# A change to a kernel

A Trainium2 kernel in raw Bass. Each change is traced through the code before it is run; then its result is given, and at the end why.

## The inputs

From the reference program:

~~~python
D_MODEL = 1024
BATCH = 1
SEQ = 256
DEPTH = 1
N_MEM = 256
HEAD_DIM = 64
FOX_HEADS = D_MODEL // HEAD_DIM
FOX_W = FOX_HEADS * HEAD_DIM
SB_HEADS = D_MODEL // HEAD_DIM
SB_W = SB_HEADS * HEAD_DIM
LRU_W = D_MODEL
LRU_BLOCKS = D_MODEL // HEAD_DIM
LRU_BW = LRU_W // LRU_BLOCKS
LRU_CONV = 4
LRU_C = 8.0
MEM_HEADS = 4
MEM_HD = D_MODEL // MEM_HEADS
MEM_W = MEM_HEADS * MEM_HD
N_BRANCH = 4
BRANCH_W = D_MODEL
D_FF = ((8 * D_MODEL // 3 + 255) // 256) * 256
FFN_CONV = 3
Q_BLOCK = 128
EPS = 1e-6
N_IN = 3 * FOX_W + FOX_HEADS + 2 * LRU_W + 3 * SB_W + MEM_W + N_BRANCH * D_MODEL
DEPTH_2 = 2
GRID_W = 64
CTX_LEN = 256
BRANCH_W_2 = 512
NA_HEADS = 8
NA_DH = BRANCH_W_2 // NA_HEADS
NA_WIN_R = 8
NA_WIN_C = 16
DA_HEADS = 4
DA_DH = 64
DA_VD = 2 * DA_DH
DA_QK = DA_HEADS * 2 * DA_DH
GM_GROUPS = 4
GM_CHUNK = 128
GM_GW = BRANCH_W_2 // GM_GROUPS
N_BRANCH_2 = 3
N_EXPERTS = 16
EC_CAPACITY = 2
EXPERT_FF = 1024
ROPE_THETA = 10000.0
ROPE_AXIS = DA_DH // 2
N_MOD = 6
def setup_inputs(seed=0):
    out = dict(first_inputs(seed))
    for name, value in second_inputs(seed + 1).items():
        if name != "x":
            out[name + "_2"] = value
    return out
def setup_inputs(seed=0):
    import zlib
    import numpy as np
    out = dict(_drawn_inputs(seed))
    spreads = {}
    factors = {'attn_norm_g': 5.416,
     'mem_norm_g': 8.0,
     'fox_q_norm_g': 8.0,
     'fox_k_norm_g': 8.0,
     'lru_conv_b': 4.619,
     'lru_b_a': 21.411,
     'lru_b_x': 8.0,
     'mem_q_norm_g': 8.0,
     'mem_k_norm_g': 8.0,
     'b_gate': 8.0,
     'ffn_norm_g': 4.198,
     'ffn_conv_b': 8.0,
     'g_norm1_2': 3.32,
     'g_norm2_2': 4.277,
     'na_rpb_2': 25.742,
     'da_lam_q1_2': 7.172,
     'da_lam_k1_2': 8.0,
     'da_lam_q2_2': 5.335,
     'da_lam_k2_2': 43.196,
     'da_subln_g_2': 25.078,
     'gm_ln_g_2': 5.86,
     'gm_ln_b_2': 8.0,
     'gm_b_s_2': 3.535}
    for name, (base, spread) in spreads.items():
        noise = np.random.default_rng([zlib.crc32(name.encode()), seed]).standard_normal(out[name].shape)
        drawn = base * np.exp(spread * noise) if base else spread * noise
        out[name] = jnp.asarray(drawn.astype(out[name].dtype))
    for name, factor in factors.items():
        out[name] = (out[name] * factor).astype(out[name].dtype)
    return out
~~~

## The kernel

This version passes the check below. Parts that the changes do not touch are left out, as marked.

~~~python
import math
from contextlib import ExitStack
import numpy as np
import concourse.bass as bass
from concourse import mybir
F32 = mybir.dt.float32
F32R = mybir.dt.float32r
ACT = mybir.ActivationFunctionType
ALU = mybir.AluOpType
AX = mybir.AxisListType
P = 128
D = 1024
DC = D // P
T = 256
# ... lines 15 to 19 left out
LAYERS = 2
BW = 512
BC = BW // P
# ... lines 23 to 25 left out
MODC = 6 * DC
# ... lines 27 to 35 left out
NB = 8
# ... lines 37 to 40 left out
CONSTS = {}
# ... lines 42 to 76 left out
PIECES = STREAM_WORDS // PIECE
# ... lines 78 to 83 stand in the diff
RAW[PIECES:] = PAST
# ... lines 85 to 87 left out
def _mark():
    at = 22 * 4
    def steps(part, slots, split):
        nonlocal at
        for slot in slots:
            at += split
            if ada_step(part, slot):
                RAW[at:at + 2] = ADA
# ... lines 96 to 102 stand in the diff
        if layer == 0:
# ... lines 104 to 110 left out
def _block_places(layer):
    oldest = EXPERTS_AT[layer] // 2 % R
    pairs = [f"ring{((oldest + 1) // 2 + j) % 3}" for j in range(3)]
# ... lines 114 to 132 left out
def _mark_low():
    split = np.array(SPLIT_AT)
# ... lines 135 to 141 stand in the diff
    def __init__(self, who):
        self.who = who
# ... lines 144 to 155 left out
    def base(self, kind):
        return self.rounds.get(kind, 0)
    def add(self, kind, n):
        self.rounds[kind] = self.base(kind) + n
    def piece_use(self, piece, k=0, unit=1, period=4):
        v = unit * (piece // period + k)
        return v if self.i is None else v + self.i * (unit * (self.pieces_per // period))
    def split_use(self, piece, k=0):
# ... lines 164 to 172 left out
    def set_ring(self, banks):
        while len(self.places) < self.g:
            self.place(len(self.places))
        assert len(self.places) == self.g, (self.who, len(self.places), self.g)
        self.ring, self.turn = list(banks), 0
# ... lines 178 to 185 left out
    def bank(self, g=None):
        return self.place(self.g if g is None else g)[0]
    def bank_use(self, k=0, g=None):
        v = self.place(self.g if g is None else g)[1] + k
        return v if self.i is None else v + self.i * self.banks_per
# ... lines 191 to 196 left out
def build(nc, a, out):
    ctx = ExitStack()
    with ctx:
        sb = lambda name, shape: ctx.enter_context(nc.sbuf_tensor(name, shape, F32))
        sem = lambda name: ctx.enter_context(nc.semaphore(name))
        extra = sb("extra", [P, BLOCK])
        with ExitStack() as place:
            ring = place.enter_context(nc.sbuf_tensor("ring", [P, R, WORDS], F32))
# ... lines 205 to 224 left out
        ps = ctx.enter_context(nc.psum_tensor("ps", [P, 8, 512], F32))
        def cst(name):
            lo, hi = CONSTS[name]
            return const[:, lo:hi]
        def p1(name, c=0, n=1):
            lo = PAR1[name][0] + c
            return par[:, lo:lo + n]
        def p2(name, c=0, n=1):
            lo = PAR2[name][0] + c
# ... lines 234 to 239 left out
        def wk(at, *shape):
            n = int(np.prod(shape))
            v = WK[:, at:at + n]
            if len(shape) == 1:
                return v
            names = "abcd"[:len(shape)]
            return v.rearrange(f"p ({' '.join(names)}) -> p {' '.join(names)}",
                               **{x: s for x, s in zip(names[1:], shape[1:])})
# ... lines 248 to 254 left out
        bank_free = [sem(f"bank_free{b}") for b in range(NB)]
# ... lines 256 to 300 left out
        y_hi = sem("y_hi")
        y_lo = sem("y_lo")
# ... lines 303 to 343 left out
        placed = sem("placed")
# ... lines 345 to 350 stand in the diff
            def __init__(self, eng, sem):
                self.eng, self.sem, self.n, self.i, self.per = eng, sem, 0, None, 0
            def __call__(self, ins):
                ins.then_inc(self.sem, 1)
                self.n += 1
                self.eng.wait_ge(self.sem, self.n if self.i is None else self.n + self.i * self.per)
# ... lines 357 to 365 left out
        def split_hi(act, cur):
# ... lines 367 to 372 left out
            nc.scalar.activation(piece_hi[:, no % 4, :], ring[:, slot, at:at + PIECE], ACT.Copy).then_inc(hi_done[no % 4], 1)
# ... lines 374 to 404 left out
        def next_piece(eng, cur, n=1):
# ... lines 406 to 469 left out
        def bank_parts(pe, cur, parts, turn=False):
# ... lines 471 to 482 left out
        def read_bank(eng, cur, mine, op, piece=False):
            b = cur.bank()
            if mine:
                eng.wait_ge(bank_full[b], cur.bank_use(1))
                if piece:
                    eng.sem_inc(piece_used[cur.p % 4], 1)
                op(ps[:, b, :]).then_inc(bank_free[b], 1)
            cur.g += 1
            if piece:
                next_piece(eng, cur)
        def skip_fm(eng, cur, banks, kc=DC):
            for j in range(banks):
                read_bank(eng, cur, False, None, piece=(kc == DC or j % 2 == 1))
        def fm_banks(pe, cur, moving, n, banks, kc=DC, ready=None):
            for c in range(banks):
                b = cur.bank()
                if cur.taken_before():
                    pe.wait_ge(bank_free[b], cur.bank_use())
                for k in range(kc):
                    block = c * kc + k
                    if block % 8 == 0:
                        hi, lo = piece_of(pe, cur)
                    if ready and c == 0:
                        ready(k)
                    at = slice(block % 8 * P, (block % 8 + 1) * P)
                    last = three(ps[:, b, 0:n], (hi[:, at], lo[:, at]), moving(k), k == 0, k == kc - 1)
                    if block % 8 == 7 and k < kc - 1:
                        last.then_inc(piece_used[(cur.p - 1) % 4], 1)
                last.then_inc(bank_full[b], 1)
                cur.g += 1
        def in_a(c0=0):
            return lambda n: lambda k: (AH[:, k, c0:c0 + n], AL[:, k, c0:c0 + n])
        def tm_piece(pe, cur, t0, tt, j):
            banks = [cur.bank(cur.g + m) for m in range(tt)]
            hi, lo = piece_of(pe, cur)
# ... lines 518 to 534 left out
        def copies(eng, who, cur, dst, banks, n, scale=1.0, func=None, tm=False, first=0, passed=0):
# ... lines 536 to 538 left out
                def op(bank, j=j):
                    to, src = dst(j), bank[:, 0:n]
                    if len(to.shape) == 3:
                        src = src.rearrange("p (a t) -> p a t", a=to.shape[1])
                    if who == "act":
                        return nc.scalar.activation(to, src, func or ACT.Copy, scale=scale)
                    return nc.vector.tensor_scalar(to, src, scale, None, ALU.mult)
                mine = who == "act" if func or j % 2 == 0 else who == "dve"
                read_bank(eng, cur, mine, op, piece=not tm or j == first + banks - 1)
        def split_x_act(act, cur, groups):
            for src_, hi in groups:
                nc.scalar.activation(hi, src_, ACT.Copy).then_inc(x_hi, 1)
            cur.add("x", len(groups))
        def split_x_dve(dve, cur, groups):
            for n, (src_, hi, lo) in enumerate(groups):
                dve.wait_ge(x_hi, cur.base("x") + n + 1)
                nc.vector.tensor_tensor(lo, src_, f32(hi), ALU.subtract).then_inc(x_lo, 1)
# ... lines 556 to 560 left out
        def skip_banks(cur, n):
            cur.g += n
# ... lines 563 to 583 left out
        def att_pe(pe, cur, at, also=lambda slot: None, idle_n=(0, 0)):
            nk, n, per = at["nk"], at["n"], at["per"]
            kc = nk // P
            base, cbase = cur.base("att"), cur.base("att_c")
            chunks = att_chunks(at)
            def scores(r):
                if at["bias"]:
                    pe.wait_ge(att_read, CREDIT + cur.base("att_b") + r - (nk == T))
                else:
                    pe.wait_ge(att_exp, CREDIT + base + r - (nk == T))
                dst = scores_of(r, nk)
                for qt in range(2):
                    for a in range(2):
                        pairs = at["qk"](r, a, qt)
                        for j, (l, m) in enumerate(pairs):
                            last = nc.tensor.matmul(dst[:, a, qt, :], l, m, start=(j == 0),
                                                    stop=(j == len(pairs) - 1))
                last.then_inc(att_scores, 1)
# ... lines 602 to 608 stand in the diff
                pe.wait_ge(att_probs, CREDIT + base + r + 1)
                col = 0
# ... lines 611 to 618 left out
            def product(r):
                pe.wait_ge(att_saved, CREDIT + base + r)
                pe.wait_ge(att_copied, CREDIT + cbase + (r + 1) * len(chunks))
                parts = at["pv"](r)
                width = at["heads_beside"]
# ... lines 624 to 630 stand in the diff
            if nk == T:
# ... lines 632 to 653 left out
        def att_act(act, cur, steps, at, also=lambda slot: None):
            nk, n, per = at["nk"], at["n"], at["per"]
            kc = nk // P
            base, cbase = cur.base("att"), cur.base("att_c")
            chunks = att_chunks(at)
            def exps(r):
                act.wait_ge(att_nmax, CREDIT + base + r + 1)
                t = t_of(r, nk)
                if not at["bias"]:
                    act.wait_ge(att_turned, CREDIT + cbase + (r + 1 - t_places(nk)) * len(chunks))
                for a in range(2):
                    for qt in range(2):
                        src = t[:, a, qt, :] if at["bias"] else scores_of(r, nk)[:, a, qt, :]
                        last = nc.scalar.activation(t[:, a, qt, :], src, ACT.Exp,
                                                    bias=nmax[r % 2][:, a, qt:qt + 1],
                                                    accum_out=sums_[r % 2][:, a, qt:qt + 1])
                last.then_inc(att_exp, 1)
            def copy(r, j):
# ... lines 672 to 680 left out
                nc.scalar.activation(dst, src, ACT.Copy).then_inc(att_copied, 1)
            def save(r):
# ... lines 683 to 705 left out
        def att_dve(dve, cur, steps, at, also=lambda slot: None):
            nk, n, per = at["nk"], at["n"], at["per"]
            base, cbase = cur.base("att"), cur.base("att_c")
            nch = len(att_chunks(at))
            def maxima(r):
# ... lines 711 to 716 left out
                if at["bias"]:
                    dve.wait_ge(att_turned, CREDIT + cbase + (r + 1 - t_places(nk)) * nch)
# ... lines 719 to 755 left out
        def pair_att(n, nk, q, q0, k, k0, v, v0, y, y0, per, bias=None, diff=False):
            kc = nk // P
            def qk(r, a, qt):
                h = slice(64 * a, 64 * a + 64)
                return [(q[h, r, q0 + qt * P:q0 + (qt + 1) * P], k[h, r, k0:k0 + nk])]
            def pv(r):
# ... lines 762 to 764 left out
                return [(slice(64 * a, 64 * a + 64), 0,
                         [(v[:, v0 + k_, r * P + 64 * a:r * P + 64 * a + 64], pt_all[:, a, k_, :])
# ... lines 767 to 773 stand in the diff
        Y2 = wk(10496, 3, BC, 2 * T)
        NAB = wk(16640, 4, 2, 2, T)
        K2, V2, Q2 = wk(6400, BC, 2 * T), wk(8448, 4, BW), Y2[:, 0]
# ... lines 777 to 782 stand in the diff
            for c in range(DC):
                bank_parts(pe, cur, [(P, m * P, P, [(src[:, tt, c * P:(c + 1) * P], ident)])
                                     for m, tt in enumerate(tiles)], turn=True)
        def turn_in_read(eng, who, cur, tiles, col0, behind=None):
            n = len(tiles) * P
            for c in range(DC):
                def op(bank, c=c):
                    dst = XT[:, c, col0:col0 + n]
                    if who == "act":
                        return nc.scalar.activation(dst, bank[:, 0:n], ACT.Copy)
                    return nc.vector.tensor_copy(dst, bank[:, 0:n])
# ... lines 794 to 800 left out
        def square_act(act, cur, sq, n, c, *written):
            for g in written:
                act.wait_ge(bank_free[cur.bank(g)], cur.bank_use(1, g))
# ... lines 804 to 813 left out
        def norm_sums_pe(pe, cur, sq, n):
            sq, added = sq
            b, base = cur.bank(), cur.base("norm")
            if cur.taken_before():
                pe.wait_ge(bank_free[b], cur.bank_use())
# ... lines 819 to 830 left out
        def norm_spread_pe(pe, cur, n):
            b = cur.bank()
            if cur.taken_before():
                pe.wait_ge(bank_free[b], cur.bank_use())
# ... lines 835 to 853 left out
        def main_norm_act(act, cur, steps, n, shift=None, split=True, streams=None):
# ... lines 855 to 879 left out
        def main_norm_dve(dve, cur, steps, n, gain, shift=None, split=True, streams=None, between=lambda: None):
# ... lines 881 to 912 left out
        def norm_ready(pe, cur, n, streams=None):
# ... lines 914 to 933 left out
        HEADS_OUT = wk(0, 4, D)
# ... lines 935 to 952 left out
        def head_norm_pe(pe, cur, h, pieces=0, piece=lambda j: None, between=lambda: None, late=None):
# ... lines 954 to 982 left out
        def head_norm_act(act, cur, steps, h, after_squares=lambda: None, ahead=lambda: None, between=lambda: None, late=None):
# ... lines 984 to 996 left out
        def qk_written(eng, cur, behind=0):
            for g in (cur.g - behind - 2, cur.g - behind - 1):
                eng.wait_ge(bank_free[cur.bank(g)], cur.bank_use(1, g))
        def head_norm_dve(dve, cur, steps, h, ahead=lambda: None, between=lambda: None, late=None):
# ... lines 1001 to 1022 left out
                def op(bank, c=c):
                    for x, _, cols, gain, _ in h["parts"]:
                        ins = nc.vector.scalar_tensor_tensor(x[:, c, :], x[:, c, :], gain(c), bank[:, cols.start * P:cols.stop * P],
                                                             ALU.mult, ALU.mult)
                    return ins
# ... lines 1028 to 1040 left out
        def v_pe(pe, cur, kv=0):
# ... lines 1042 to 1054 left out
        def v_read(eng, who, cur, h, passed=0):
# ... lines 1056 to 1137 left out
        def fox_act(act, cur, also):
# ... lines 1139 to 1148 left out
            for r in range(HEADS // 2):
                act.wait_ge(att_turned, CREDIT + r + 1)
                act.wait_ge(att_y, CREDIT + r)
                nc.scalar.activation(fox_pt, ps[:, 4:6, 0:TRI], ACT.Copy).then_inc(att_copied, 1)
# ... lines 1153 to 1156 left out
                nc.scalar.activation(YT[:, 0, r, :], ps[:, 4, 0:T], ACT.Copy).then_inc(att_saved, 1)
# ... lines 1158 to 1191 left out
        def mem_qk(r, a_, qt):
            c = 4 * r + 2 * a_
            return [(MQ[:, c + j, qt * P:(qt + 1) * P], MK[:, c + j, :]) for j in range(2)]
        def mem_pv(r):
            def v(k, d):
                return MV[:, 4 * k + d // 2, d % 2 * P:(d % 2 + 1) * P]
            return [(slice(0, P), (2 * a_ + d) * T, [(v(k, 4 * r + 2 * a_ + d), pt_all[:, a_, k, :])
# ... lines 1199 to 1206 stand in the diff
        SB_PT = wk(14 * SB + 2, 2, TRI)
        assert 14 * SB + 2 + 2 * TRI <= 6400
        z_ps = [ps[:, b:b + 2, 0:SB] for b in (0, 2)]
# ... lines 1210 to 1215 stand in the diff
            dst = MK if i < DC else MQ
            copies(eng, who, cur, lambda j: dst[:, j, :], 1, T, first=i % DC)
# ... lines 1218 to 1257 left out
        def sb_act(act, cur, steps):
            def betas(r):
                act.wait_ge(sb_z, CREDIT + r + 1)
                act.wait_ge(sb_w, CREDIT + r - 1)
                nc.scalar.activation(SB_B[r % 2][:, :, 0:SB - 1], z_ps[r % 2][:, :, 0:SB - 1], ACT.Sigmoid).then_inc(sb_b, 1)
                act.wait_ge(sb_e, CREDIT + r - 1)
                rest = SB_N[r % 2][:, 0:2 * SB].rearrange("p (a k) -> p a k", a=2)
                nc.scalar.activation(rest[:, :, 0:SB - 1], z_ps[r % 2][:, :, 0:SB - 1], ACT.Sigmoid, scale=-1.0).then_inc(sb_n, 1)
            def save(r):
# ... lines 1267 to 1327 left out
                    def op(bank, j=j):
                        to = VT[:, j, h * 512:(h + 1) * 512]
                        if who == "act":
                            return nc.scalar.activation(to, bank, ACT.Copy)
                        return nc.vector.tensor_copy(to, bank)
# ... lines 1333 to 1359 left out
                    def op(bank):
                        nc.scalar.activation(LR[:, i, :], bank[:, 0:T], ACT.Sigmoid, bias=p1("b_a", i))
                        return nc.scalar.activation(LI[:, i, :], bank[:, T:2 * T], ACT.Sigmoid, bias=p1("b_x", i))
# ... lines 1363 to 1381 left out
        def lru_dve(dve, cur, steps):
            flat = lambda x: x.rearrange("p a t -> p (a t)")
            for i in range(24):
# ... lines 1385 to 1409 left out
                if i < DC:
                    skip_banks(cur, 1)
# ... lines 1412 to 1418 stand in the diff
                nonlocal slot
                fm_banks(pe, cur, moving, n, 2 * DC // kc, kc)
                if ada is not None:
# ... lines 1422 to 1434 stand in the diff
        def mix_hi_act(c, n):
            nc.scalar.activation(AH[:, c, 0:n], MIXT[:, c, 0:n], ACT.Copy).then_inc(mix_hi, 1)
        def mix_lo_pool(pool, cur, n, chunks):
            for c in chunks:
                pool.wait_ge(mix_hi, cur.base("mix") + c + 1)
# ... lines 1440 to 1459 stand in the diff
                        read_bank(act, cur, False, None, piece=(kc == DC or j % 2 == 1))
                        if last and j > 0:
# ... lines 1462 to 1468 stand in the diff
                nonlocal slot
                if ada is not None:
                    ada_dve(dve, cur, ada, slot)
                slot += 1
            steps(nc.vector.memset(MIXT[:, :, 0:n], 0.0))
            dve.drain().then_inc(gate_used, 1)
            cur.add("merge", 1)
# ... lines 1476 to 1491 stand in the diff
                    dve.drain().then_inc(gate_used, 1)
            if ada is not None:
                ada_dve(dve, cur, ada, slot)
            cur.add("merge", 2 * branches)
            cur.add("y", branches)
        def out_pe(pe, cur, n):
            fm_banks(pe, cur, in_a()(n), n, DC, ready=lambda k: pe.wait_ge(mix_lo, cur.base("mix") + k + 1))
            cur.add("mix", DC)
        def out_act(act, cur, n, sq):
            g = cur.g
            act.wait_ge(bank_free[cur.bank(g - 1)], cur.bank_use(1, g - 1))
# ... lines 1503 to 1508 left out
        def out_dve(dve, cur, n, gain=None):
# ... lines 1510 to 1512 left out
                    def op(bank, c=c):
                        if gain is None:
                            return nc.vector.tensor_tensor(XT[:, c, 0:n], XT[:, c, 0:n], bank[:, 0:n], ALU.add)
                        for st in range(n // T):
                            tok = slice(st * T, (st + 1) * T)
                            ins = nc.vector.scalar_tensor_tensor(XT[:, c, tok], bank[:, tok], gain(c, st),
                                                                 XT[:, c, tok], ALU.mult, ALU.add)
                        return ins
# ... lines 1521 to 1528 left out
        def up_loop(eng, cur, tile_, steps=None, per=0):
# ... lines 1530 to 1540 left out
        def up_dve(dve, cur, steps):
            def par1(name, i):
                lo = PAR1[name][0] + i
# ... lines 1544 to 1547 left out
                    def op(bank, j=j):
                        return nc.vector.tensor_copy(FG_RAW[:, j, :], bank[:, 0:T])
# ... lines 1550 to 1567 left out
                    def op(bank, f=f):
                        return nc.vector.tensor_tensor(f, f, bank[:, 0:T], ALU.mult)
# ... lines 1570 to 1581 left out
        def down_read(eng, cur, read, behind=None):
# ... lines 1583 to 1689 left out
                def op(bank, j=j):
                    to, src = dst[:, 2 * j:2 * j + 2, cols], bank.rearrange("p (m c) -> p m c", m=2)
                    if who == "act":
                        return nc.scalar.activation(to, src, ACT.Copy)
                    return nc.vector.tensor_copy(to, src)
# ... lines 1695 to 1697 left out
        def rope_pe(pe, cur, i, piece_g):
            x, _, _ = qk3(i, T)
# ... lines 1700 to 1758 left out
        def lam_dve(dve, cur, steps, lam_init, g):
            dve.wait_ge(bank_free[cur.bank(g)], cur.bank_use(1, g))
# ... lines 1761 to 1763 left out
        def da_norm(n, lam_init):
            return head_norm([(Y2[:, 1], n, lambda c: p2("subln"), 1.0 - lam_init)], BC, P)
        GU, GV = wk(6400, 4, BW), wk(8448, 4, BW)
# ... lines 1767 to 1772 stand in the diff
                    ada_pe(pe, cur, 1, slot)
# ... lines 1774 to 1778 left out
            pe.wait_ge(loads, 16 * LOADS["ln"][layer])
# ... lines 1780 to 1788 stand in the diff
            for m in range(tt):
# ... lines 1790 to 1798 left out
        def gmlp_dve(dve, cur, steps, tt, layer, lam_init):
# ... lines 1800 to 1816 left out
            head_norm_dve(dve, cur, steps, da_norm(tt * P, lam_init), between=layer_norm)
# ... lines 1818 to 1824 stand in the diff
                        u = GU[:, m, g * P:(g + 1) * P]
                        ins = nc.vector.scalar_tensor_tensor(u, bank[:, g * P:(g + 1) * P], p2("b_s", g), u,
# ... lines 1827 to 1836 stand in the diff
        XIN1 = wk(0, DC, EXPERTS, CAP)
# ... lines 1838 to 1866 left out
        def route_pe(pe, cur, st, ada):
# ... lines 1868 to 1871 left out
            if cur.taken_before():
                pe.wait_ge(bank_free[b], cur.bank_use())
# ... lines 1874 to 2173 left out
        def scatter_dve(dve, cur, st, layer, behind=lambda c: None):
            dve.wait_ge(moe_added, cur.base("back") + 24)
            for c in range(DC):
                def op(bank, c=c):
                    for s in range(st):
                        tok = slice(s * T, (s + 1) * T)
                        ins = nc.vector.scalar_tensor_tensor(XT[:, c, tok], bank[:, tok], MOD[:, layer * MODC + 5 * DC + c, s:s + 1],
                                                             XT[:, c, tok], ALU.mult, ALU.add)
                    return ins
# ... lines 2183 to 2234 left out
        block = ctx.enter_context(nc.Block())
# ... lines 2236 to 2238 left out
        def _(sp):
# ... lines 2240 to 2323 left out
            rows = out.rearrange("a (m p) d -> p (a m) d", p=P)
            sp.wait_ge(rows_act, 2)
            sp.dma_start(rows[:, 0, :], OUT[:, 0, :]).then_inc(stored, 16)
            sp.wait_ge(rows_dve, 2)
            sp.dma_start(rows[:, 1, :], OUT[:, 1, :]).then_inc(stored, 16)
            sp.wait_ge(stored, 32)
        @block.tensor
        def _(pe):
# ... lines 2332 to 2354 left out
            idle_bank(pe, cur, 2)
# ... lines 2356 to 2366 stand in the diff
            barrier(pe, cur)
# ... lines 2368 to 2378 left out
            for layer in range(LAYERS):
# ... lines 2380 to 2396 left out
                cur.set_ring(range(6) if layer == 0 else range(NB))
# ... lines 2398 to 2404 stand in the diff
                barrier(pe, cur)
# ... lines 2406 to 2421 left out
        def _(act):
# ... lines 2423 to 2436 left out
            head_norm_act(act, cur, steps, fox_norm,
                          ahead=lambda: v_read(act, "act", cur, 0), between=lambda: next_piece(act, cur, 2),
# ... lines 2439 to 2455 left out
            cur.set_ring(range(NB))
# ... lines 2457 to 2468 stand in the diff
            barrier(act, cur)
# ... lines 2470 to 2476 left out
            for layer in range(LAYERS):
# ... lines 2478 to 2492 left out
                if n > T:
                    att_act(act, cur, steps, da_ctx, also=lambda i: gated_read(act, "act", cur, 5 + i, n // P))
# ... lines 2495 to 2505 stand in the diff
                barrier(act, cur)
# ... lines 2507 to 2523 left out
        def _(dve):
# ... lines 2525 to 2548 left out
            barrier(dve, cur)
# ... lines 2550 to 2560 stand in the diff
            main_norm_dve(dve, cur, steps, T, lambda c, s: p1("ffn_g", c))
# ... lines 2562 to 2568 left out
            for layer in range(LAYERS):
# ... lines 2570 to 2586 left out
                if n > T:
                    att_dve(dve, cur, steps, da_ctx, also=lambda i: gated_read(dve, "dve", cur, 5 + i, n // P))
# ... lines 2589 to 2598 stand in the diff
                barrier(dve, cur)
                main_norm_dve(dve, cur, steps, n, lambda c, s: gmod[:, c, s:s + 1], split=False)
# ... lines 2601 to 2617 left out
        def _(pool):
# ... lines 2619 to 2689 left out
def _stream(x):
# ... lines 2691 to 2698 left out
    def fm(w, lo, hi):
        w = _rows(w)[:, :, lo:hi]
        put(w.reshape(P, w.shape[1], -1, P).transpose(0, 2, 1, 3))
# ... lines 2702 to 2706 left out
    def ada(merge, slot):
        step = ada_step(merge, slot)
        if step:
            l, g, k = step
            put(_rows(x["w_ada_2"][l][128 * k:128 * k + 128, 2048 * g:2048 * g + 2048]))
    w_in = x["w_in"][0]
    f0 = 3 * D + HEADS
    g0 = f0 + 6 * D
# ... lines 2715 to 2717 left out
    fm(w_in, f0 + 2 * D, f0 + 4 * D)
    tm(w_in, f0 + 4 * D, f0 + 5 * D)
# ... lines 2720 to 2731 stand in the diff
        fm(x["w_up"][0], FF + j * 256, FF + (j + 1) * 256)
    fm(x["w_down"][0], 0, D)
    for l in range(LAYERS):
        w = x["w_in_2"][l]
        for at, f in ((0, fm), (4, fm), (1, tm), (5, fm), (2, fm), (3, wide), (7, wide), (6, wide)):
            f(w, at * BW, (at + 1) * BW)
        if l == 0:
# ... lines 2739 to 2748 stand in the diff
            for slot in range(DC, 3 * DC):
                ada(1, slot)
# ... lines 2751 to 2757 left out
    at = 0
# ... lines 2759 to 2764 left out
def _constants():
# ... lines 2766 to 2783 left out
    for p in range(P):
        first = p % 32 < 16
# ... lines 2786 to 2790 left out
    for name, (lo, hi) in CONSTS.items():
# ... lines 2792 to 2795 left out
    for name, (lo, hi) in table.items():
# ... lines 2797 to 2799 left out
def _layout(x):
# ... lines 2801 to 2803 left out
    w_in = x["w_in"][0]
# ... lines 2805 to 2856 left out
~~~

## The check

Each version is built for the chip and then run in the instruction-level simulator with its race detector on. The run must end, and the outputs must be finite and agree with the reference within bounds. A version can fail by a data race, a semaphore race, a deadlock, NaN or inf, wrong values, a read of memory that it has not written, or a refusal by the build. The simulator fills memory that was never written with NaN and refuses most reads of bytes that still belong to an earlier tile.

## Change 1, to the kernel above

~~~diff
--- before.py
+++ after.py
@@ -78,6 +78,7 @@
 BLOCK_PIECES = ((6 + 4 + 6 + 6 + 16 + 2 + FC // 2) * TILE + FC * D) // PIECE
 MERGE_PIECES = 3 * 2 * (TILE + BC * 512) // PIECE + 2 * TILE // PIECE
 MIX_PIECES = (8 * TILE + 3 * 2 * (TILE + BC * 512) + 2 * TILE) // PIECE
+GATES_AHEAD = {"first": 4, 0: 2, 1: 4}
 ADA_GROUPS = {0: ((0, 0), (0, 1), (0, 2)), 1: ((1, 0), (1, 1), (1, 2))}
 ADA_NO = {group: n for n, group in enumerate(ADA_GROUPS[0] + ADA_GROUPS[1])}
 RAW = np.zeros(PIECES + 64, int)
@@ -96,7 +97,8 @@
                 at += 2
                 if ada_step(part, slot)[2] == DC - 1:
                     ADA_LAST[ada_step(part, slot)[:2]] = at - 1
-    steps(0, range(32), 2)
+    at += GATES_AHEAD["first"]
+    steps(0, range((64 - GATES_AHEAD["first"]) // 2), 2)
     at += BLOCK_PIECES - 22 * 4 - 64
     for layer in range(LAYERS):
         at += MIX_PIECES - MERGE_PIECES
@@ -135,7 +137,7 @@
     block = 226
     layer = MIX_PIECES
     for lo, hi in ((24, 40), (88, 152), *((block + l * layer + 12, block + l * layer + 32) for l in range(LAYERS)),
-                   (block + 32, block + 35)):
+                   *((block + l * layer + 32, block + l * layer + 35 + GATES_AHEAD[l]) for l in range(LAYERS))):
         GPS_LOW[split[lo:hi]] = True
 _mark_low()
 class Cursor:
@@ -345,6 +347,7 @@
         conv_done = sem("conv_done")
         silu_done = sem("silu_done")
         gate_used = sem("gate_used")
+        gates_open = sem("gates_open")
         looped = [att_scores, att_nmax, att_read, att_exp, att_probs, att_turned, att_copied,
                   att_y, att_saved, sb_y, sb_saved, sb_z, sb_b, sb_n, sb_e, sb_w, sb_turned, sb_copied]
         class Steps:
@@ -602,7 +605,7 @@
             def turn(r, j):
                 t = t_of(r, nk)
                 pe.wait_ge(att_copied, CREDIT + cbase + r * len(chunks) + j)
-                if at["y_bank"] < 6:
+                if at["y_bank"](r) == 4:
                     pe.wait_ge(att_saved, CREDIT + base + r)
                 if j == 0 and r in (0, n - 1):
                     idle_products(pe, idle_n[r > 0], ps[:, 4, 0:2 * P])
@@ -624,7 +627,7 @@
                 for at_ in range(0, len(parts), width):
                     for j in range(kc):
                         for rows, col, pairs in parts[at_:at_ + width]:
-                            last = nc.tensor.matmul(ps[rows, at["y_bank"] + col // 512, col % 512:col % 512 + T], *pairs[j],
+                            last = nc.tensor.matmul(ps[rows, at["y_bank"](r) + col // 512, col % 512:col % 512 + T], *pairs[j],
                                                     start=(j == 0), stop=(j == kc - 1))
                 last.then_inc(att_y, 1)
             scores(0)
@@ -767,7 +770,7 @@
                           for k_ in range(kc)]) for a in range(2)]
             def save(r):
                 return y[:, r, y0:y0 + T], ps[:, 4, 0:T]
-            return dict(n=n, nk=nk, per=per, y_bank=4, heads_beside=1 if diff else 2, diff=diff, bias=bias, qk=qk, pv=pv, save=save)
+            return dict(n=n, nk=nk, per=per, y_bank=lambda r: 4, heads_beside=1 if diff else 2, diff=diff, bias=bias, qk=qk, pv=pv, save=save)
         YT = wk(6400 + 6144, 4, DC, T)
         QT, KT, VT = wk(6400, DC, T), wk(6400 + 2048, DC, T), wk(6400 + 4096, TT, D)
         CUM = wk(6400 + 6144 + 2048, 16, TRI)
@@ -777,6 +780,7 @@
         K3, V3, Q3 = Y2[:, 2], wk(16640, 4, BW), Y2[:, 1]
         MIXT = wk(0, DC, 2 * T)
         GATE = wk(4096, 4, 2 * T)
+        LATER_GATE = wk(16640, 4, 2 * T)
         XIN_TM = wk(0, 4, D)
         CTX_TM = wk(SPARE, 2, D)
         def turn_in_pe(pe, cur, src, tiles):
@@ -1199,8 +1203,8 @@
                                                                           for k in range(2)])
                     for a_ in range(2) for d in range(2)]
         def mem_save(r):
-            return (YT[:, 3, 4 * r:4 * r + 4, :].rearrange("p (b c) t -> p b (c t)", b=2), ps[:, 6:8, :])
-        mem_att = dict(n=2, nk=T, per=0, y_bank=6, heads_beside=1, diff=False, bias=None, qk=mem_qk, pv=mem_pv, save=mem_save)
+            return (YT[:, 3, 4 * r:4 * r + 4, :].rearrange("p (b c) t -> p b (c t)", b=2), ps[:, 2 * r:2 * r + 2, :])
+        mem_att = dict(n=2, nk=T, per=2, y_bank=lambda r: 2 * r, heads_beside=1, diff=False, bias=None, qk=mem_qk, pv=mem_pv, save=mem_save)
         SB_B = [wk(at, 2, SB) for at in (0, 2 * SB)]
         SB_N = [wk(at, 2 * SB + 1) for at in (4 * SB, 6 * SB + 1)]
         SB_W = [wk(at, 2, SB) for at in (8 * SB + 2, 10 * SB + 2, 12 * SB + 2)]
@@ -1210,6 +1214,18 @@
         SB_ROUNDS = HEADS // 2
         MK, MQ = YT[:, 3], KT
         MV = XT[:, :, T:2 * T]
+        def raw_gate_read(eng, who, cur, c, reader):
+            def op(bank):
+                if who == "act":
+                    return nc.scalar.activation(gate_at(T, 0, c), bank[:, 0:T], ACT.Identity, bias=p1("b_gate", c))
+                return nc.vector.tensor_scalar(gate_at(T, 0, c), bank[:, 0:T], p1("b_gate", c), None, ALU.add)
+            read_bank(eng, cur, who == reader, op, piece=True)
+        def mem_gate_pe(pe, cur, slot):
+            if 1 <= slot <= 3:
+                gate_ahead_pe(pe, cur, T)
+        def mem_gate_read(eng, who, cur, slot):
+            if 1 <= slot <= 3:
+                raw_gate_read(eng, who, cur, slot, "dve")
         def mem_piece_pe(pe, cur, i):
             fm_banks(pe, cur, in_a(T if i < DC else 0)(T), T, 1)
         def mem_piece_read(eng, who, cur, i):
@@ -1412,7 +1428,13 @@
         def y_split(kc, n):
             v = WKR[:, 6400:6400 + 4096].rearrange("p (s k t) -> p s k t", s=2, k=kc)
             return v[:, 0, :, 0:n], v[:, 1, :, 0:n]
-        def merge_pe(pe, cur, branches, kc, n, ada=None):
+        def gate_at(n, h, j):
+            if n == T:
+                return GATE[:, j, h * T:(h + 1) * T]
+            return (GATE, LATER_GATE)[h][:, j, :]
+        def gate_ahead_pe(pe, cur, n):
+            fm_banks(pe, cur, in_a()(n), n, 1)
+        def merge_pe(pe, cur, branches, kc, n, ahead, ada=None):
             yh, yl = y_split(kc, n)
             slot = 0
             def two_pieces(moving, kc):
@@ -1422,13 +1444,11 @@
                     ada_pe(pe, cur, ada, slot)
                 slot += 1
             for i in range(branches):
-                for h in range(2):
-                    for _ in range(2):
-                        two_pieces(in_a()(n), DC)
-                    if h == 0:
-                        pe.wait_ge(y_lo, cur.base("y") + 1 + i)
-                    for _ in range(kc // 4):
-                        two_pieces(lambda k: (yh[:, k, :], yl[:, k, :]), kc)
+                for _ in range((8 - (0 if i else ahead)) // 2):
+                    two_pieces(in_a()(n), DC)
+                pe.wait_ge(y_lo, cur.base("y") + 1 + i)
+                for _ in range(2 * kc // 4):
+                    two_pieces(lambda k: (yh[:, k, :], yl[:, k, :]), kc)
             if ada is not None:
                 ada_pe(pe, cur, ada, slot)
             cur.add("y", branches)
@@ -1440,20 +1460,25 @@
                 nc.gpsimd.tensor_tensor(AL[:, c, 0:n], MIXT[:, c, 0:n], f32(AH[:, c, 0:n]), ALU.subtract).then_inc(mix_lo, 1)
             if chunks[-1] == DC - 1:
                 cur.add("mix", DC)
-        def merge_act(act, cur, branches, kc, n, y, bias):
+        def gate_act(act, cur, i, c, n, bias):
+            def op(bank):
+                b = {} if bias is None else {"bias": bias(i, c)}
+                return nc.scalar.activation(gate_at(n, c // 4, c % 4), bank[:, 0:n], ACT.Sigmoid, **b)
+            read_bank(act, cur, True, op, piece=True)
+        def merge_act(act, cur, branches, kc, n, y, ahead, bias):
             yh, _ = y_split(kc, n)
             for i in range(branches):
+                act.wait_ge(gate_used, cur.base("merge") + 1 + i * 2)
+                nc.scalar.activation(yh, y[:, i, :, 0:n], ACT.Copy).then_inc(y_hi, 1)
+                if i == 0 and bias is not None:
+                    open_ = GATE[:, 0:ahead, 0:n]
+                    nc.scalar.activation(open_, open_, ACT.Sigmoid).then_inc(gates_open, 1)
+                for c in range(0 if i else ahead, DC):
+                    gate_act(act, cur, i, c, n, bias)
                 for h in range(2):
-                    act.wait_ge(gate_used, cur.base("merge") + 1 + h + i * 2)
-                    if h == 0:
-                        nc.scalar.activation(yh, y[:, i, :, 0:n], ACT.Copy).then_inc(y_hi, 1)
-                    for j in range(4):
-                        def op(bank, j=j):
-                            b = {} if bias is None else {"bias": bias(i, 4 * h + j)}
-                            return nc.scalar.activation(GATE[:, j, 0:n], bank[:, 0:n], ACT.Sigmoid, **b)
-                        read_bank(act, cur, True, op, piece=True)
                     last = (i, h) == (branches - 1, 1)
                     if last:
+                        act.wait_ge(gate_used, cur.base("merge") + 2 + i * 2)
                         for c in range(4):
                             mix_hi_act(c, n)
                     for j in range(4):
@@ -1462,7 +1487,7 @@
                             act.wait_ge(bank_free[cur.bank(cur.g - 2)], cur.bank_use(1, cur.g - 2))
                             mix_hi_act(3 + j, n)
             cur.add("merge", 2 * branches + 1)
-        def merge_dve(dve, cur, steps, branches, kc, n, y, ada=None):
+        def merge_dve(dve, cur, steps, branches, kc, n, y, ahead, ada=None, opened=False):
             yh, yl = y_split(kc, n)
             slot = 0
             def behind_two():
@@ -1476,16 +1501,23 @@
             for i in range(branches):
                 dve.wait_ge(y_hi, cur.base("y") + 1 + i)
                 nc.vector.tensor_tensor(yl, y[:, i, :, 0:n], f32(yh), ALU.subtract).then_inc(y_lo, 1)
+                for _ in range((8 - (0 if i else ahead)) // 2):
+                    skip_fm(dve, cur, 2)
+                    behind_two()
+                gates_end = cur.g
                 for h in range(2):
-                    for _ in range(2):
-                        skip_fm(dve, cur, 2)
-                        behind_two()
-                    dve.wait_ge(bank_free[cur.bank(cur.g - 1)], cur.bank_use(1, cur.g - 1))
+                    if i == 0 and 4 * h + 4 <= ahead:
+                        if opened:
+                            dve.wait_ge(gates_open, 1)
+                    else:
+                        g = gates_end - 5 + 4 * h
+                        dve.wait_ge(bank_free[cur.bank(g)], cur.bank_use(1, g))
                     for j in range(4):
                         def op(bank, j=j):
-                            steps(nc.vector.tensor_tensor(GATE[:, j, 0:n], GATE[:, j, 0:n], bank[:, 0:n], ALU.mult))
+                            gate = gate_at(n, h, j)
+                            steps(nc.vector.tensor_tensor(gate, gate, bank[:, 0:n], ALU.mult))
                             m = MIXT[:, 4 * h + j, 0:n]
-                            return nc.vector.tensor_tensor(m, m, GATE[:, j, 0:n], ALU.add)
+                            return nc.vector.tensor_tensor(m, m, gate, ALU.add)
                         read_bank(dve, cur, True, op, piece=(kc == DC or j % 2 == 1))
                         if (j + 1) * kc % (2 * DC) == 0:
                             behind_two()
@@ -1767,6 +1799,9 @@
         GWS = wk(18688, 4, P)
         GLN = wk(18688 + 512, 2, BW)
         GST = wk(18688 + 1536, 4, 8)
+        def gates_ahead_of_tile(layer, m, tt):
+            n = GATES_AHEAD[layer]
+            return (m + 1) * n // tt - m * n // tt
         def gmlp_pe(pe, cur, tt, layer, lam_init):
             if layer == 0:
                 for slot in range(4):
@@ -1780,9 +1815,11 @@
             for m in range(tt):
                 pe.wait_ge(ln_done, cur.base("ln") + m + 1)
                 bank_parts(pe, cur, [(P, g * P, P, [(GWS[:, g, :], GV[:, m, g * P:(g + 1) * P])]) for g in range(4)])
+            mixed = cur.g - tt
             for m in range(tt):
-                g = cur.g - tt
-                pe.wait_ge(bank_free[cur.bank(g)], cur.bank_use(1, g))
+                for _ in range(gates_ahead_of_tile(layer, m, tt)):
+                    gate_ahead_pe(pe, cur, tt * P)
+                pe.wait_ge(bank_free[cur.bank(mixed + m)], cur.bank_use(1, mixed + m))
                 bank_parts(pe, cur, [(P, c * P, P, [(GU[:, m, c * P:(c + 1) * P], ident)]) for c in range(BC)], turn=True)
             cur.add("ln", tt)
         def gmlp_act(act, cur, steps, tt, layer, lam_init):
@@ -1818,7 +1855,7 @@
             split_ahead(dve, cur)
             dve.wait_ge(gelu_done, cur.base("gelu") + tt + 1)
             cur.add("gelu", tt + 1)
-        def gmlp_mix_dve(dve, cur, steps, tt):
+        def gmlp_mix_dve(dve, cur, steps, tt, layer):
             for m in range(tt):
                 def op(bank, m=m):
                     for g in range(4):
@@ -1827,10 +1864,16 @@
                                                              ALU.add, ALU.mult)
                     return ins
                 read_bank(dve, cur, True, op)
+            for m in range(tt):
+                skip_fm(dve, cur, gates_ahead_of_tile(layer, m, tt))
+                skip_banks(cur, 1)
+        def gmlp_mix_act(act, cur, tt, layer):
             skip_banks(cur, tt)
-        def gmlp_mix_act(act, cur, tt):
-            skip_banks(cur, tt)
+            gate = 0
             for m in range(tt):
+                for _ in range(gates_ahead_of_tile(layer, m, tt)):
+                    gate_act(act, cur, 0, gate, tt * P, None)
+                    gate += 1
                 read_bank(act, cur, True, lambda bank, m=m: nc.scalar.activation(
                     Y2[:, 2, :, m * P:(m + 1) * P], bank.rearrange("p (c t) -> p c t", c=BC), ACT.Copy))
         XIN = wk(0, DC, EXPERTS, 2, CAP)
@@ -2356,11 +2399,13 @@
             barrier(pe, cur)
             cur.set_ring(range(NB))
             head_norm_pe(pe, cur, mem_norm, 4, lambda j: tm_piece(pe, cur, T, TT, j), between=lambda: v_pe(pe, cur, T))
+            gate_ahead_pe(pe, cur, T)
             barrier(pe, cur)
-            att_pe(pe, cur, mem_att)
+            cur.set_ring((6, 7))
+            att_pe(pe, cur, mem_att, also=lambda i: mem_gate_pe(pe, cur, i))
             barrier(pe, cur)
             cur.set_ring(range(6))
-            merge_pe(pe, cur, 4, DC, T, ada=0)
+            merge_pe(pe, cur, 4, DC, T, GATES_AHEAD["first"], ada=0)
             cur.set_ring(range(NB))
             out_pe(pe, cur, T)
             norm_sums_pe(pe, cur, SQ_OUT, T)
@@ -2398,7 +2443,7 @@
                 gmlp_pe(pe, cur, n // P, layer, 0.0)
                 barrier(pe, cur)
                 cur.set_ring(range(NB))
-                merge_pe(pe, cur, 3, BC, n)
+                merge_pe(pe, cur, 3, BC, n, GATES_AHEAD[layer])
                 out_pe(pe, cur, n)
                 cur.set_ring(range(6) if layer == 0 else range(NB))
                 norm_sums_pe(pe, cur, SQ_MIX, n)
@@ -2457,12 +2502,14 @@
             head_norm_act(act, cur, steps, mem_norm, ahead=lambda: mem_v_read(act, "act", cur, 0),
                           between=lambda: mem_v_read(act, "act", cur, 1))
             table(steps, ACT.Exp)
+            raw_gate_read(act, "act", cur, 0, "act")
             barrier(act, cur)
-            att_act(act, cur, steps, mem_att)
+            cur.set_ring((6, 7))
+            att_act(act, cur, steps, mem_att, also=lambda i: mem_gate_read(act, "act", cur, i))
             table(steps, ACT.Sigmoid)
             barrier(act, cur)
             cur.set_ring(range(6))
-            merge_act(act, cur, 4, DC, T, YT, lambda i, c: p1("b_gate", i * DC + c))
+            merge_act(act, cur, 4, DC, T, YT, GATES_AHEAD["first"], lambda i, c: p1("b_gate", i * DC + c))
             cur.set_ring(range(NB))
             out_act(act, cur, T, SQ_OUT)
             table(steps, ACT.Sqrt)
@@ -2495,11 +2542,11 @@
                     barrier(act, cur)
                 cur.set_ring(range(6) if layer == 0 else range(NB))
                 gmlp_act(act, cur, steps, n // P, layer, 0.0)
-                gmlp_mix_act(act, cur, n // P)
                 table(steps, ACT.Sigmoid)
+                gmlp_mix_act(act, cur, n // P, layer)
                 barrier(act, cur)
                 cur.set_ring(range(NB))
-                merge_act(act, cur, 3, BC, n, Y2, None)
+                merge_act(act, cur, 3, BC, n, Y2, GATES_AHEAD[layer], None)
                 out_act(act, cur, n, SQ_MIX)
                 table(steps, ACT.Sqrt)
                 cur.set_ring(range(6) if layer == 0 else range(NB))
@@ -2550,11 +2597,13 @@
             cur.set_ring(range(NB))
             head_norm_dve(dve, cur, steps, mem_norm, ahead=lambda: mem_v_read(dve, "dve", cur, 0),
                           between=lambda: mem_v_read(dve, "dve", cur, 1))
+            raw_gate_read(dve, "dve", cur, 0, "act")
             barrier(dve, cur)
-            att_dve(dve, cur, steps, mem_att)
+            cur.set_ring((6, 7))
+            att_dve(dve, cur, steps, mem_att, also=lambda i: mem_gate_read(dve, "dve", cur, i))
             barrier(dve, cur)
             cur.set_ring(range(6))
-            merge_dve(dve, cur, steps, 4, DC, T, YT, ada=0)
+            merge_dve(dve, cur, steps, 4, DC, T, YT, GATES_AHEAD["first"], ada=0, opened=True)
             cur.set_ring(range(NB))
             out_dve(dve, cur, T)
             barrier(dve, cur)
@@ -2589,10 +2638,10 @@
                     barrier(dve, cur)
                 cur.set_ring(range(6) if layer == 0 else range(NB))
                 gmlp_dve(dve, cur, steps, n // P, layer, lam_init)
-                gmlp_mix_dve(dve, cur, steps, n // P)
+                gmlp_mix_dve(dve, cur, steps, n // P, layer)
                 barrier(dve, cur)
                 cur.set_ring(range(NB))
-                merge_dve(dve, cur, steps, 3, BC, n, Y2)
+                merge_dve(dve, cur, steps, 3, BC, n, Y2, GATES_AHEAD[layer])
                 out_dve(dve, cur, n, gain=lambda c, s: MOD[:, layer * MODC + 2 * DC + c, s:s + 1])
                 gmod_dve(dve, steps, "g2", 6 * layer + 4)
                 cur.set_ring(range(6) if layer == 0 else range(NB))
@@ -2720,12 +2769,14 @@
     fm(x["w_mem_kv"][0], 0, D)
     fm(w_in, f0 + 5 * D, f0 + 6 * D)
     tm(x["w_mem_kv"][0], D, 2 * D)
+    two = -(GATES_AHEAD["first"] // 2)
     for n in range(4):
-        for h in range(2):
-            for j, w, at in ((0, w_in, g0 + n * D), (1, w_in, g0 + n * D), (2, x["w_branch"][0, n], 0), (3, x["w_branch"][0, n], 0)):
-                at += h * 512 + j % 2 * 256
-                fm(w, at, at + 256)
-                ada(0, 8 * n + 4 * h + j)
+        for w, at in ((w_in, g0 + n * D), (x["w_branch"][0, n], 0)):
+            for j in range(4):
+                fm(w, at + j * 256, at + j * 256 + 256)
+                if two >= 0:
+                    ada(0, two)
+                two += 1
     fm(x["w_out"][0], 0, D)
     for j in range(FC // 2):
         fm(x["w_up"][0], j * 256, (j + 1) * 256)
@@ -2739,10 +2790,10 @@
             for slot in range(DC):
                 ada(1, slot)
         for n in range(3):
+            lo = 8 * BW + n * D
+            for j in range(4):
+                fm(w, lo + 256 * j, lo + 256 * j + 256)
             for h in range(2):
-                lo = 8 * BW + n * D + h * 512
-                for j in range(2):
-                    fm(w, lo + 256 * j, lo + 256 * j + 256)
                 fm(x["w_branch_2"][l, n], h * 512, h * 512 + 512)
         fm(x["w_out_2"][l], 0, D)
         if l == 0:
~~~

### Trace

1. Hunks in order.
- `GATES_AHEAD = {"first": 4, 0: 2, 1: 4}` is new.
- `_mark` skips 4 pieces, then walks 30 ada slots instead of 32.
- `_mark_low` widens the `GPS_LOW` ranges for both layers.
- Semaphore `gates_open` is added.
- `att_pe` takes `y_bank` as a function of `r`; `mem_att` gets `per=2` and moves y from banks 6:8 to `2r:2r+2`.
- `LATER_GATE = wk(16640, 4, 2 * T)` is added.
- `raw_gate_read`, `mem_gate_pe` and `mem_gate_read` are added.
- `gate_at` and `gate_ahead_pe` are added; the merge functions for PE, ACT and DVE run all gates of a branch, then all its products.
- The gmlp functions interleave early gates with the transposes.
- The engine programs add the early gates, ring `(6, 7)` and an earlier Sigmoid table.
- `_stream` is reordered to match.

2. First stream. Per branch `n` it emits 4×256 gate columns, then 4×256 branch columns, with `two` starting at -2. The pairs with two = -2 and -1 carry no ada, which is 4 pieces; then `two` runs 0..29. `_mark` adds 4 and walks `range((64-4)//2)` = 30 slots of 2 pieces, so 4 + 60 = 64 and `at += BLOCK_PIECES - 22 * 4 - 64` still balances. PE consumes one gate before attention and three inside it, then (8-4)//2 = 2 pairs and 2*8//4 = 4 pairs in branch 0, then 8 pairs for each other branch: 30 slots. The three agree.

3. Are ada steps lost in slots 30 and 31? `ADA_GROUPS[0]` names three groups and `[2] == DC - 1` ends each, so 24 steps are needed. Part 1 places its 24 in `range(DC)` and `range(DC, 3 * DC)`. The body of `ada_step` is left out; 30 slots leave room for 24, and the stream and the mark both ask the same function.

4. DVE slots. In branch 0 the gate loop gives 2 `behind_two` calls. With kc=8, `(j + 1) * kc % 16 == 0` at j=1 and 3 gives 4 more, equal to PE's 6. In later branches it is 4+4=8. With kc=4, the products give one call per half, and PE gives 2*4//4=2 calls of four banks. These match.

5. Layer stream. Each branch has four `fm` of 256 (8 gate pieces), then two halves of `w_branch_2`: 4×4=16 blocks, 2 pieces each. PE does 8 gate banks, then 2 calls of 4 banks with two banks per piece. Layer 0's first DC ada slots stand before the gates in the stream, and `gmlp_pe` issues its ada slots before the gate loop. The order agrees.

6. Memory attention PSUM. Round 0's y goes to banks 0:2 and round 1's to 2:4. Does y overwrite live scores? `scores_of` is left out; with four [P,256] maps it needs two banks. If it alternates by round, y takes its own round's scores. `turn` waits for `att_probs` of that round, and the probabilities come after the exps that read the scores; `product` also waits for `att_copied` of all chunks. With n=2 no third score round arrives. Round 1 also waits `att_saved` for round 0.
The matmul index `2 * r + col // 512` and the save `ps[:, 2 * r:2 * r + 2, :]` name the same banks. Two parts share a bank at columns 0 and 256, but `heads_beside=1` ends one group before the next starts, so the bit clearing described in the Trainium skill's PSUM page does no damage.

7. `turn` tests `y_bank(r) == 4`. For the pair attentions it is true as before; for memory it gives 0 and 2, so no wait, as 6 gave none. Transposes use banks 4 and 5 (`ps[:, 4:6...]` in the similar fox code), away from y.

8. Early gates on ring `(6, 7)`. The three slots 1..3 take banks 6, 7, 6. PE, ACT and DVE each call `set_ring((6, 7))` after their barrier, and each advances one bank and one piece per slot. The first gate is counted by all three before the barrier and read by ACT; the others are read by DVE. The third gate reuses bank 6, and `taken_before` leads to the wait on `bank_free`, which DVE supplies at slot 1. The hidden `also` scheduling is the one `da_ctx` already uses on ACT and DVE. Ada starts only in the merge, so banks 6 and 7 are not shared with it here.

9. Legality. DVE uses `tensor_scalar(..., p1("b_gate", c), None, ALU.add)` with a PSUM input, an SBUF output and a [P,1] scalar. ACT uses Identity with a bias; the ScalarE page says identity appears in every table set, so the Exp table serves. All are fp32.

10. Opening. `GATE[:, 0:4, 0:T]` was written by ACT (c=0) and DVE (c=1..3) before the barrier. After it ACT applies Sigmoid in place and increments `gates_open`; DVE waits `gates_open >= 1` before its first product for h=0, i=0. It is incremented once and waited on once. For c=4..7, `gate_at` picks columns T:2T of GATE, disjoint from the opened part.

11. Merge waits. DVE increments `gate_used` once after the memset and once per (i, h): 1+2*branches, matching ACT's `cur.add`. ACT waits base+1+2i: all products of the previous branch are done, so yh and both gate halves may be overwritten. In the last branch it waits base+2+2i before `mix_hi_act` 0..3: the first MIXT half is complete. That write also replaces AH, but every gate matmul of the merge has already been read out by ACT itself. No cycle appears: PE gates need ACT, ACT needs the preceding products, and those are already issued.

12. DVE gate waits. `gates_end - 5 + 4 * h` is gate 3 for h=0 and gate 7 for h=1. Layer 0 with two early gates has c=2..7 in the merge, so -5 is still c=3. Layer 1 (ahead 4) skips h=0 because the gates were finished before the barrier. ACT is strict FIFO by the TensorE page's queue note, and the bank wait names the last gate of the half.

13. gmlp order. For layer 0, taking tt=4, the early gates fall at m=1 and m=3; for layer 1 with tt=2, two per tile. PE does gates, then a transpose, per tile; ACT does the same; DVE does `skip_fm` then `skip_banks(cur, 1)`. `mixed + m` equals the old moving `cur.g - tt`. DVE has issued all its mix reads before it skips, so the six-bank ring cannot close a cycle. The Sigmoid table now precedes those gates; the transposes use Copy.

14. Low splits. Pieces 32 up to 35+G of each layer are now Pool's. G gates plus the same three-piece margin are covered, and for the first merge 88..152 was already Pool's. Pool's body is left out; the table is shared, so responsibility is not doubled.

15. Overlaps. LATER_GATE spans words 16640..18688. Y2 ends at 10496+6144=16640 and GWS starts at 18688; V3 and NAB lie in that range but belong to attentions before the barrier. GATE spans 4096..6144 and is now written during memory attention and gmlp. GU, GV and Y2 start at 6400 or later, and K, V, Q at 6400 or later. Does the attention's `t_of` or `pt_all`, or a norm scratch, lie in 4096..6144? Those definitions are left out, so this cannot be closed from the printed lines; no printed buffer live at that time meets GATE.

16. Weighing. Counts, ring order, stream order and semaphore totals all close. The riskiest new access is the raw gate write into GATE during memory attention; its consumer is closed by `dve.wait_ge(gates_open, 1)`, while scratch overlap rests on lines left out. No printed line yields a fault, so a pass is forecast, with a race over hidden scratch as the remaining risk.

Verdict before the run: it passes the check (chance of passing: 75 in 100).

### Result

The version failed with a semaphore race.

~~~text
SemaphoreRace: DVE (I-19191) increments semaphore 115:piece_used1 from 25 to 26 and is not ordered after SP (I-22378)'s wait for it >= 25, which can be met by Activation (I-16251) (incremented it to 25) and also by this update: on hardware the wait may pass after either.
~~~

## Trying a fix

The message names two unordered increments of `piece_used1`: Activation's to 25 and DVE's to 26, while SP waits for 25. Likely `cur.p` counts raw ada pieces too. The first merge starts at 88: gates 88 to 93, ada 94 and 95, gates 96 and 97, ada 98 and 99, products 100 and 101. 97 // 4 + 1 is 25, Activation's last gate; 101 // 4 + 1 is 26, DVE's second product. With ada pieces unsplit, product 101 likely reuses gate 93's split buffer, so nothing orders it after 97. Formerly DVE waited for every gate emitted so far; the change's first half waits only for `gates_open`, or for gate 3. DVE must wait for the branch's last gate where ada pieces intervene; the layer merges hold none.

~~~diff
--- before.py
+++ after.py
@@ -1506,4 +1506,6 @@
                     behind_two()
                 gates_end = cur.g
+                if ada is not None:
+                    dve.wait_ge(bank_free[cur.bank(gates_end - 1)], cur.bank_use(1, gates_end - 1))
                 for h in range(2):
                     if i == 0 and 4 * h + 4 <= ahead:
~~~

Activation increments `piece_used` before it frees the gate's bank, so DVE's wait on the last gate orders every product increment of the branch after all its gate increments. The same wait already stands before the second half, so its count is sound. No cycle is visible: DVE has finished the skips and ada calls of those gates. The remaining risk is an ada increment unordered against a later gate, since ada pieces now also fall between gates in hidden code. Chance of passing: 66 in 100.

The patched version passed the check.

The run confirms that the added wait is enough for the check; the patched version was not run on a chip. For the check the patch cures the fault. It gives up the overlap, in the first merge, of DVE's work on the first four products of a branch with ACT's reads of that branch's last four gates. The counting of ada pieces and the reuse of gate 93's split buffer by product 101 rest on left-out lines. The forecast's "now also fall between gates" is false: the old `_stream` already put `ada` after each gate pair.

## Why change 1 failed

An increment that a `>=` wait did not count is safe when it is ordered after that wait, or after the increments that the wait counted. The message reports an update ordered after neither.

Before the change the order came from the gate wait in `merge_dve`, on the bank of `cur.g - 1`: it guarded the gate's data and, with it, the order of the piece increments.

A chip is probably unharmed (not run). DVE increments after the product's `bank_full`, and the PSUM page says matmuls complete in program order, so the gate's piece has been read by then.

On a chip. Only the checker objects to this; by the code and the pages no harm to the result on a chip follows (not run).

The trace in hindsight. Step 12 stopped short. What it says of the gates holds, but it judged "the bank wait names the last gate of the half" and layer 1 "skips h=0 because the gates were finished" only as protection for GATE data. It did not check that the removed wait on `cur.g - 1`, the last gate then issued, also ordered DVE's piece increments after ACT's.

The line `eng.sem_inc(piece_used[cur.p % 4], 1)` in `read_bank`, with `eng` being ACT or DVE, shows two producers of one semaphore. Walking `_mark` through branch 0, with an ada step taken in each of the first two slots, would have set a gate and a product on the same semaphore with no wait between them.

Step 10 correctly saw that `gates_open` guards the opened gates, but of gates 4 to 7 it says only where their data lies, not how ACT's reads of them are ordered against DVE's products. Step 16's "semaphore totals all close" treated totals as order: a correct total does not say which engine makes each value. Its "No printed line yields a fault" was false: `read_bank` and the new waits in `merge_dve` are printed. Step 2's piece counts are right.

To carry over. When a change lets one engine run past a wait on another because the data it needs is ready, check every semaphore that both engines increment: the removed wait may also have fixed which update makes each value.
